# A change to a kernel

A Trainium2 kernel in raw Bass. Each change is traced through the code before it is run; then its result is given, and at the end why.

## The inputs

From the reference program:

~~~python
D_MODEL = 1024
BATCH = 1
SEQ = 2048
DEPTH = 2
DEC_BATCH = 8
DEC_SEQ = 1
PAST_LEN = 4096
PAGE_SIZE = 128
HEAD_DIM = 64
GROUP_W = D_MODEL // 4
CONV_W = GROUP_W
CONV_K = 3
RWKV_W = GROUP_W
RWKV_HEADS = RWKV_W // HEAD_DIM
LORA_W = 64
LORA_A = 64
RWKV_SHIFT_W = 3 * RWKV_W + LORA_W + LORA_A
MLA_HEADS = GROUP_W // HEAD_DIM
Q_RANK = 256
KV_RANK = 128
NOPE_DIM = 64
ROPE_DIM = 32
V_DIM = HEAD_DIM
MLA_W = MLA_HEADS * V_DIM
N_MEM = 256
MEM_HEADS = 4
MEM_W = MEM_HEADS * HEAD_DIM
D_MIX = CONV_W + RWKV_W + MLA_W + MEM_W
IN_SPLITS = (CONV_W, CONV_W, CONV_W, CONV_W, RWKV_SHIFT_W, RWKV_W, Q_RANK, KV_RANK, ROPE_DIM, MLA_W, MEM_W, MEM_W)
D_IN = 4 * CONV_W + RWKV_SHIFT_W + RWKV_W + Q_RANK + KV_RANK + ROPE_DIM + MLA_W + 2 * MEM_W
RWKV_SPLITS = (RWKV_W, RWKV_W, RWKV_W, LORA_W, LORA_A)
Q_BLOCK = 128
RMS_EPS = 1e-6
LNX_EPS = 64e-5
ROPE_BASE = 10000.0
DECAY_SCALE = 0.6065306597
MLA_SCALE = (NOPE_DIM + ROPE_DIM) ** -0.5
NEG_INF = -1e30
~~~

The reference program's inputs, by name, type and shape:

~~~text
x_prompt: float32 [1, 2048, 1024]
x_sample: float32 [8, 1, 1024]
cache_ckv: float32 [2, 320, 128, 128]
cache_krope: float32 [2, 320, 128, 32]
cache_mem_k: float32 [2, 8, 256, 4, 64]
cache_mem_v: float32 [2, 8, 256, 4, 64]
state_conv: float32 [2, 8, 2, 256]
state_rwkv_shift: float32 [2, 8, 896]
state_rwkv: float32 [2, 8, 4, 64, 64]
page_table: int32 [8, 32]
mem_prompt: float32 [1, 256, 1024]
pre_norm_g: float32 [2, 1024]
post_norm_g: float32 [2, 1024]
w_in: float32 [2, 1024, 3360]
w_out: float32 [2, 1024, 1024]
conv_w: float32 [2, 3, 256]
rwkv_mu: float32 [2, 896]
rwkv_w0: float32 [2, 256]
rwkv_w2: float32 [2, 64, 256]
rwkv_a0: float32 [2, 256]
rwkv_a2: float32 [2, 64, 256]
rwkv_k_k: float32 [2, 256]
rwkv_k_a: float32 [2, 256]
rwkv_r_k: float32 [2, 4, 64]
rwkv_lnx_g: float32 [2, 256]
rwkv_lnx_b: float32 [2, 256]
mla_q_norm_g: float32 [2, 256]
mla_w_uq: float32 [2, 256, 384]
mla_kv_norm_g: float32 [2, 128]
mla_w_uk: float32 [2, 128, 4, 64]
mla_w_uv: float32 [2, 128, 4, 64]
mem_norm_g: float32 [2, 1024]
w_mem_k: float32 [2, 1024, 256]
w_mem_v: float32 [2, 1024, 256]
~~~

## The kernel

This version passes the check below. Parts that the changes do not touch are left out, as marked.

~~~python
from contextlib import ExitStack
import concourse.bass as bass
import numpy as np
from concourse import mybir
F32 = mybir.dt.float32
BF16 = mybir.dt.bfloat16
I32 = mybir.dt.int32
ALU = mybir.AluOpType
ACT = mybir.ActivationFunctionType
AX = mybir.AxisListType.X
MULT, ADD, SUB, POW, MAX, MIN = ALU.mult, ALU.add, ALU.subtract, ALU.pow, ALU.max, ALU.min
P = 128
# ... lines 13 to 15 left out
S = 2048
NS = 8
T = 256
# ... lines 19 to 22 left out
NH = 4
PAST, PAGE, NPHYS = 4096, 128, 320
NPG = PAST // PAGE
R, RD, NOPE = 128, 32, 64
# ... lines 27 to 52 left out
CONSTS = [("ident", 128), ("bones", 128), ("ones", 128), ("mgram", 192), ("m1t", 64), ("mlev", 6 * 64),
# ... lines 54 to 62 left out
def constants():
# ... lines 64 to 73 left out
    lev = [(lr // (2 * w) == lq // (2 * w)) & (lr % (2 * w) >= w) & (lq % (2 * w) < w) for w in (1, 2, 4, 8, 16, 32)]
    put("m1t", ((lq // 2 == lr // 2) & (lq % 2 == 1) & (lr % 2 == 0)) * 1.0)
    put("mlev", np.concatenate(lev, 1) * 1.0)
    put("id64", (r % 64 == np.arange(64)[None, :]) * 1.0)
    put("scan", np.broadcast_to((np.arange(T) % C != 0)[None, :] * 1.0, (P, T)))
# ... lines 79 to 83 left out
def rope_tables():
    half = RD // 2
    inv = np.power(np.float32(10000.0), (-np.arange(half, dtype=np.float32) / np.float32(half)))
# ... lines 87 to 107 left out
    def at(self, it, k):
        return it * self.n + (k + self.base)
def build_program(nc, a):
    ctx = ExitStack()
    with ctx:
# ... lines 113 to 157 left out
        XX = sb("XX", [P, NH, 2, P])
# ... lines 159 to 174 left out
        PP = [ctx.enter_context(nc.psum_tensor(f"bank{i}", [P, 512], F32)) for i in range(8)]
# ... lines 176 to 181 left out
        An = [flat3(OO)[:, i * 256:(i + 1) * 256].rearrange("p (h t) -> p h t", h=NH) for i in (0, 1)]
        Om = [flat3(OO)[:, i * 256:(i + 1) * 256].rearrange("p (h t) -> p h t", h=NH) for i in (2, 3)]
# ... lines 184 to 189 left out
        Qs = [flat4(PT)[:, i * 256:(i + 1) * 256].rearrange("p (h t) -> p h t", h=NH) for i in range(2)]
        XI = [flat4(XX)[:, i * 512:(i + 1) * 512].rearrange("p (k h t) -> p k h t", k=2, h=NH) for i in range(2)]
# ... lines 192 to 240 left out
        mlev = K("mlev").rearrange("p (a q) -> p a q", a=6)
        def bc(ap, shape):
            return ap.broadcast_to(shape)
# ... lines 244 to 308 left out
        s_qrd = sig("inverse_first_read", 10)
        s_xx = sig("inverse_second_product", 10)
        s_xxr = sig("inverse_updated", 10)
# ... lines 312 to 402 left out
        def _(sp):
# ... lines 404 to 408 left out
            for l in range(L):
# ... lines 410 to 444 left out
                put(postg[:, :], a["post_norm_g"][sl, :].broadcast_to([P, D]))
# ... lines 446 to 557 left out
        def _(pe):
            def mm(out, lhsT, rhs, start=True, stop=True):
                return pe.matmul(out, lhsT, rhs, start=start, stop=stop, skip_group_check=True)
# ... lines 561 to 613 left out
            def rest(B, n):
                for s in range(B.steps, B.steps + n):
                    if s < 16:
                        tile(B, 17 + s // 8, s % 8, s % 8 + 1)
                    elif s < 24:
                        h, t = (s - 16) // 2, s % 2
                        if s % 4 == 0:
                            pe.wait_ge(s_qn.h, s_qn.at(B.it, 1))
                            pe.wait_ge(s_pa.h, s_pa.at(B.ip, 18 + h // 2))
                        q = mm(PP[6 + h // 2][:, (h % 2) * T:(h % 2 + 1) * T], wuq[:, t, h, :], qd[:, t, :], t == 0, t == 1)
                        if s % 4 == 3:
                            q.then_inc(s_qp.h, 1)
                    elif s < 28:
                        h = s - 24
                        if h == 0:
                            pe.wait_ge(s_qpr.h, s_qpr.at(B.it, 1))
                        q = mm(PP[6][64 * (h % 2):64 * (h % 2) + 64, (h // 2) * T:(h // 2 + 1) * T], wukn[:, h * NOPE:(h + 1) * NOPE], ckr[:, :])
                        if h == 3:
                            q.then_inc(s_ql.h, 1)
                    elif s < 32:
                        j = (s - 28) // 2
                        if s == 28:
                            pe.wait_ge(s_qpr.h, s_qpr.at(B.it, 2))
                            pe.wait_ge(s_krr.h, s_krr.at(B.it, 1))
                        if s % 2 == 0:
                            tr(PP[7][:, j * P:(j + 1) * P], ckr[:, j * P:(j + 1) * P], P)
                        else:
                            q = tr(PP[7][:, T + j * RD:T + (j + 1) * RD], krr[:, j * P:(j + 1) * P], RD)
                        if s == 31:
                            q.then_inc(s_kr.h, 1)
                    elif s < 34:
                        if s == 32:
                            pe.wait_ge(s_qla.h, s_qla.at(B.it, 1))
                        q = mm(PP[6][:, (s - 32) * T:(s - 31) * T], ckr[:, (s - 32) * P:(s - 31) * P], wuv[:, :])
                        if s == 33:
                            q.then_inc(s_kr.h, 1)
                    else:
                        tile(B, 19 + (s - 34) // 8, (s - 34) % 8, (s - 34) % 8 + 1)
                B.steps += n
# ... lines 653 to 666 left out
                                  pr[r0:r0 + 64, 6, 1:1 + B.n])
                last.then_inc(s_lo.h, 1)
            def key_norms(B):
                pe.wait_ge(s_sq.h, s_sq.at(B.it, 1))
                mm(halves(6, B.n), bones, T2[:, :, 0:B.n]).then_inc(s_sqd.h, 1)
            def latent_norms(B):
                pe.wait_ge(s_sq.h, s_sq.at(B.it, 2))
                mm(PP[7][:, 0:B.n], ones, sqn[:, 0, 0:B.n])
                mm(PP[7][:, T:T + B.n], ones, sqn[:, 1, 0:B.n], True, False)
                mm(PP[7][:, T:T + B.n], ones, sqn[:, 2, 0:B.n], False, True).then_inc(s_sqd.h, 1)
            def bonus(B):
                pe.wait_ge(s_sq.h, s_sq.at(B.it, 3))
                mm(halves(3 if B.prompt else 6, B.n), bones, T2[:, :, 0:B.n]).then_inc(s_sqd.h, 1)
            def queries(B):
                n = B.n
                pe.wait_ge(s_qn.h, s_qn.at(B.it, 1))
                pe.wait_ge(s_lor.h, s_lor.at(B.it, 1))
                for h in range(NH):
                    for t in range(2):
                        last = mm(PP[4 + h // 2][:, (h % 2) * T:(h % 2) * T + n], wuq[:, t, h, :],
                                  qd[:, t, 0:n], t == 0, t == 1)
                last.then_inc(s_qp.h, 2)
            def latent_queries(B):
                n = B.n
                pe.wait_ge(s_bor.h, s_bor.at(B.it, 1))
                pe.wait_ge(s_qpr.h, s_qpr.at(B.it, 2))
                pe.wait_ge(s_qlr.h, s_qlr.at(B.l, 1))
                for h in range(NH):
                    last = mm(PP[4 + h // 2][:, (h % 2) * T:(h % 2) * T + n], wukT[:, h, :], Q96[0:NOPE, h, 0:n])
                last.then_inc(s_ql.h, 1)
            def latents(B):
                w = min(B.n, P)
                pe.wait_ge(s_qla.h, s_qla.at(B.it, 1))
                pe.wait_ge(s_krr.h, s_krr.at(B.it, 1))
                for j in range(B.tiles):
                    tr(PP[5][0:w, j * P:j * P + P], ckr[:, j * P:j * P + w], P)
                    last = tr(PP[6][0:w, j * RD:(j + 1) * RD], krr[:, j * P:j * P + w], RD)
                last.then_inc(s_kr.h, 2)
            def rwkv_chunks(B):
                ip = B.ip
                pe.wait_ge(s_pa.h, s_pa.at(ip, 15))
                bonus(B)
                pe.wait_ge(s_rt.h, s_rt.at(B.it, 1))
                def natural(j):
                    if j:
                        pe.wait_ge(s_ntr.h, s_ntr.at(ip, 2))
                        pe.wait_ge(s_anr.h, s_anr.at(ip, 1))
                    for p in range(2):
                        for i, src in enumerate((pr[:, 4 + p, 1 + j * P:1 + (j + 1) * P], Kt[:, p, j * P:(j + 1) * P],
                                                 Bp[:, p, j * P:(j + 1) * P])):
                            tr(PP[4 + p][:, i * P:(i + 1) * P], src, P)
                    for p in range(2):
                        for c in range(2):
                            for h in range(2):
                                o = 3 * P + p * 64
                                last = mm(PP[4 + h][half(c), o:o + 64], KR[half(h), p, j, 0, half(c)], Bp[half(h), p, tok(j, c)])
# ... lines 723 to 728 stand in the diff
                    for p in range(2):
                        for col, src in ((0, Bp), (P, Kt)):
                            for c in range(2):
                                for h in range(2):
                                    last = mm(PP[2 * j + h][half(c), p * T + col:p * T + col + P], src[half(h), p, tok(j, c)],
                                              KR[half(h), p, j, :, half(c)])
                    last.then_inc(s_gr.h, 1)
                def first_product(lev, j):
                    pe.wait_ge(s_om.h, s_om.at(ip, lev * 2 + j + 1))
                    if lev == 0:
                        pe.wait_ge(s_gm.h, s_gm.at(ip, j + 1))
# ... lines 740 to 751 stand in the diff
                                for c in range(2):
                                    o = T + j * P + p * 64
                                    mm(PP[1 + 2 * h][half(c), o:o + 64], gram[j][half(c), 2 * p + h, 1, :],
                                       nats[j][half(c), p, 0, half(h)], j == 0 and p == 0, False)
                def second_product(lev, j):
# ... lines 757 to 770 stand in the diff
                rest(B, 4)
                pe.wait_ge(s_bor.h, s_bor.at(B.it, 1))
                grams(1)
                rest(B, 4)
                natural(1)
                rest(B, 12)
# ... lines 777 to 785 stand in the diff
                for j in range(2):
                    for c in range(2):
                        n = j * 2 + c
                        if n == 0:
                            pe.wait_ge(s_xxr.h, s_xxr.at(ip, 9))
                        else:
                            pe.wait_ge(s_sur.h, s_sur.at(ip, n))
                        for p in range(2):
                            for h in range(2):
                                o = T + j * P + p * 64
                                last = mm(PP[1 + 2 * h][half(c), o:o + 64], KR[half(h), p, j, 0, half(c)], BD[half(h), p, :], False, True)
                        last.then_inc(s_x0.h, 1)
                        if n == 1:
                            pe.wait_ge(s_xxr.h, s_xxr.at(ip, 10))
                        if j:
                            pe.wait_ge(s_yr.h, s_yr.at(ip, c + 1))
                        for p in range(2):
                            for h in range(2):
                                mm(PP[4 + c][half(h), p * 64:(p + 1) * 64], BD[half(h), p, :], KR[half(h), p, j, 1, half(c)], p == 0, False)
                        for p in range(2):
                            for h in range(2):
                                mm(PP[2][half(h), p * 64:(p + 1) * 64], nats[j][half(c), p, 1, half(h)], nats[j][half(c), p, 0, half(h)], p == 0, False)
                        rest(B, 2)
                        pe.wait_ge(s_x0r.h, s_x0r.at(ip, n + 1))
                        for p in range(2):
                            for h in range(2):
                                last = mm(PP[0][half(c), p * P + 64 * h:p * P + 64 * h + 64], XI[j][half(c), 0, 2 * p + h, :], X0[half(c), p, half(h)])
                        last.then_inc(s_sa.h, 1)
                        rest(B, 2)
                        pe.wait_ge(s_sar.h, s_sar.at(ip, n + 1))
                        for p in range(2):
                            for h in range(2):
                                last = mm(PP[2][half(h), p * 64:(p + 1) * 64], nats[j][half(c), p, 2, half(h)], SA[half(c), p, half(h)], False, True)
                        last.then_inc(s_su.h, 1)
                        for p in range(2):
                            for h in range(2):
                                o = PP[4 + c][half(h), p * 64:(p + 1) * 64]
                                mm(o, nats[j][half(c), p, 0, half(h)], gram[j][half(c), 2 * p + h, 2, :], False, False)
                                last = mm(o, SA[half(c), p, half(h)], gram[j][half(c), 2 * p + h, 0, :], False, True)
                        last.then_inc(s_y.h, 1)
                        rest(B, 2)
                rest(B, 82 - B.steps)
            def attention(B, l, m, e):
                n0, n = steps_before(l, m, e), 8 * (m + 1)
                def scores(c):
                    _, kc, p, j, h = chunk_of(c, m)
                    w = chunk_width(B, c, m)
                    mm(PP[score_bank(c)][:, 0:w], Q96[:, 2 * p + h, j * P:(j + 1) * P],
                       keysT[:, 2 * p + h, kc * KC:kc * KC + w]).then_inc(s_as.h, 1)
                def turn(c):
                    pe.wait_ge(s_ae.h, n0 + c + 1)
                    if c >= 2:
                        pe.wait_ge(s_ar[chunk_of(c - 2, m)[4]].h, n0 // 2 + copies_of(c - 2, m) + 1)
                    for i in range(chunk_width(B, c, m) // P):
                        last = tr(PP[2 + c % 2][:, i * P:(i + 1) * P], Sm[:, c % 2, i * P:(i + 1) * P], P)
                    last.then_inc(s_at.h, 1)
                def values(x):
                    c = (2 * (x // (m + 1)) + 1) * (m + 1) + x % (m + 1)
                    _, kc, p, j, _ = chunk_of(c, m)
                    pe.wait_ge(s_ar[0].h, n0 // 2 + x + 1)
                    pe.wait_ge(s_ar[1].h, n0 // 2 + x + 1)
                    even, odd = PTe[(2 * p + j) % 2][x % (m + 1)], PTo[x % 4]
                    k = chunk_width(B, c, m) // P
                    o = slice((2 * p + j) * P, (2 * p + j + 1) * P)
                    for i in range(k):
                        first, final = x % (m + 1) == 0 and i == 0, x % (m + 1) == m and i == k - 1
                        v = vals[:, kc * 4 + i, 2 * p * HD:(2 * p + 2) * HD]
                        mm(PP[4][0:HD, o], v[:, 0:HD], even[:, i // 2, i % 2, :], first, final)
                        last = mm(PP[4][HD:P, o], v[:, HD:P], odd[:, i, :], first, final)
                    last.then_inc(s_av.h, 1)
                pe.wait_ge(s_kvd.h, s_kvd.at(B.it, 1))
                pe.wait_ge(s_krt.h, s_krt.at(B.ip, 2))
                pe.wait_ge(s_pa.h, s_pa.at(B.ip, NTILES - 2))
                pe.wait_ge(s_yr.h, s_yr.at(B.ip, 4))
                for c in range(5):
                    scores(c)
                for c in range(n):
                    turn(c)
# ... lines 864 to 886 left out
            def memory_scores(B, j):
                J = slice(j * P, (j + 1) * P)
                for h in range(2):
                    q = slice(64 * h, 64 * h + 64)
# ... lines 891 to 975 left out
            def decode(n, slot):
# ... lines 977 to 989 left out
                def rotary(half):
                    if half == 0:
# ... lines 992 to 995 left out
                    for i in range(4):
                        last = tr(PP[6][:, i * P:(i + 1) * P], krg[:, (4 * half + i) * P:(4 * half + i + 1) * P], P)
                    last.then_inc(s_dt.h, 1)
                def scores(half):
                    pe.wait_ge(s_dtr.h, s_dtr.at(n, 10 if half else 5))
                    out = [PP[7][32 * j:32 * j + 32, half * P:(half + 1) * P] for j in range(4)]
# ... lines 1002 to 1004 left out
                    for j in range(4):
                        last = mm(out[j], QRz[:, b, :], krT[half][:, j * P:(j + 1) * P], False, True)
# ... lines 1007 to 1041 left out
                elif slot == 7:
                    pe.wait_ge(s_dsr.h, s_dsr.at(n, 1))
                    for half in range(2):
                        last = tr(PP[6][:, half * P:(half + 1) * P], dS[:, half * P:(half + 1) * P], P)
# ... lines 1046 to 1112 left out
        def _(v):
            def drain():
                v.drain()
            def scalars(ap, n):
                return ap.unsqueeze(2).broadcast_to([ap.shape[0], ap.shape[1], n])
# ... lines 1118 to 1140 left out
            def shift(B, a0, a1, seen):
# ... lines 1142 to 1145 left out
                if B.prompt:
                    v.tensor_copy(halo[:, a0:a1], pr[:, a0:a1, n:n + 1].rearrange("p a o -> p (a o)"))
                    v.tensor_tensor(d, pr[:, a0:a1, 0:n], cur, SUB)
                else:
                    v.tensor_copy(raw[:, a0:a1, :], cur)
                    v.tensor_tensor(d, shs[:, a0:a1, 0:n], cur, SUB)
# ... lines 1152 to 1159 left out
            def rwkv_prepare(B):
# ... lines 1161 to 1181 left out
                if B.prompt:
# ... lines 1183 to 1185 left out
                    last = v.tensor_tensor(T3[:, :, :], Ls[:, :, :], sw[:, :, :], SUB)
# ... lines 1187 to 1268 left out
            def rotary(B, part):
                cos, sin = (cs[NOPE:NOPE + RD, i:i + 1, :].broadcast_to([RD, NH, T]) for i in range(2))
# ... lines 1271 to 1277 left out
                v.tensor_scalar(keysT[NOPE:NOPE + RD, :, bass.ds(B.tok, T)], krr[:, :].unsqueeze(1).broadcast_to([RD, NH, T]), 1.0, None, MULT)\
                    .then_inc(s_kvd.h, 1)
            def convolution(B, part):
                if part < 2:
                    convolve(T, [[u[:, p, 0:T], u[:, p, 1:1 + T]] for p in range(2)], (part,))
                    return
                v.tensor_copy(u[:, :, 0:2], u[:, :, T:T + 2])
                seen_tiles(B, 19)
                v.tensor_tensor(mix[:, 0:2, :], mix[:, 0:2, :], T3[:, :, :], MULT)
                v.wait_ge(s_ge.h, s_ge.at(B.ip, 1))
                v.scalar_tensor_tensor(sw[:, :, :], sw[:, :, :], 1.0, aa[:, :, :], ADD, MULT)
                drain()
                v.scalar_tensor_tensor(mix[:, 0:2, :], mix[:, 0:2, :], 0.5, sw[:, :, :], MULT, MULT)
            def gate(B, i, g):
                x = mix[:, 2 + 2 * i:4 + 2 * i, :]
                v.wait_ge(s_ge.h, s_ge.at(B.ip, i + 2))
                v.scalar_tensor_tensor(x, g[:, :, :], 1.0, x, ADD, MULT)
            def rotate_queries(B):
                n = B.n
                cos, sin = (cs[0:RD, i:i + 1, 0:n].broadcast_to([RD, NH, n]) for i in range(2))
                v.wait_ge(s_qp.h, s_qp.at(B.it, 2))
                tmp, qs = OT[0:RD, :, 0:n], qr[0:RD, :, 0:n]
                for i in range(2):
                    H = slice(2 * i, 2 * i + 2)
                    q = [PP[4 + i][a0:a0 + RD, :].rearrange("p (a t) -> p a t", a=2)[:, :, 0:n] for a0 in (NOPE, NOPE + RD)]
                    v.tensor_tensor(qs[:, H, :], q[0], cos[:, H, :], MULT)
                    v.tensor_tensor(tmp[:, H, :], q[1], sin[:, H, :], MULT)
                drain()
                v.tensor_tensor(qr2[:, :, :], qs, tmp, ADD).then_inc(s_qlr.h, 1)
            def rotate_keys(B):
                n = B.n
                v.wait_ge(s_cs.h, s_cs.at(B.it, 32))
                v.tensor_tensor(krp[:, 0:n], krp[:, 0:n], cs[0:RD, 1, 0:n], MULT)
                v.tensor_tensor(krr[:, 0:n], krr[:, 0:n], cs[0:RD, 0, 0:n], MULT)
                drain()
                v.tensor_tensor(krr[:, 0:n], krr[:, 0:n], krp[:, 0:n], ADD).then_inc(s_krr.h, 1)
            def store_latents(B):
                v.wait_ge(s_kr.h, s_kr.at(B.it, 1))
                v.tensor_copy(st[:, 47:48], st[:, 46:47]).then_inc(s_kvd.h, 1)
                drain()
            def rwkv_chunks(B):
                ip = B.ip
                def level_block(lev, j):
                    if lev:
                        v.wait_ge(s_q.h, s_q.at(ip, (lev - 1) * 2 + j + 1))
                    v.tensor_tensor(Om[j], An[j], mlev[:, lev + 1:lev + 2, :].broadcast_to([P, NH, 64]), MULT).then_inc(s_om.h, 1)
                for j in range(2):
                    v.wait_ge(s_gr.h, s_gr.at(ip, j + 1))
                    for h in range(2):
                        g4 = PP[2 * j + h][:, :].rearrange("p (a k t) -> p a k t", a=2, k=4)
                        v.tensor_tensor(XI[j][:, 0, h:h + 3:2, :], g4[:, :, 0, :], K("m1t").unsqueeze(1).broadcast_to([P, 2, 64]), MULT)
                        last = v.tensor_tensor(gram[j][:, h:h + 3:2, :, :], g4[:, :, 1:4, :],
                                               mgram.unsqueeze(1).broadcast_to([P, 2, 3, 64]), MULT)
                    last.then_inc(s_gm.h, 1)
                    if j == 0:
                        bonus(B)
                    v.wait_ge(s_ntr.h, s_ntr.at(ip, 2 * j + 2))
                    for h in range(2):
# ... lines 1336 to 1342 stand in the diff
                    level_block(0, j)
                    if j == 0:
                        convolution_input(B)
                        latents(B)
                for lev in range(5):
                    if lev < 4:
                        for j in range(2):
                            level_block(lev + 1, j)
                    if lev < 2:
                        convolution(B, lev)
                    elif lev < 4:
# ... lines 1354 to 1362 stand in the diff
                        Q = slice(64 * c, 64 * c + 64)
                        n = j * 2 + c
                        t = j * P + c * 64 + 63
                        v.tensor_tensor(Sd[:, :, :], BD[:, :, :], eP[:, :, t:t + 1].broadcast_to([P, 2, HD]), MULT)
                        v.wait_ge(s_x0.h, s_x0.at(ip, n + 1))
                        for h in range(2):
                            o = T + j * P
                            last = v.tensor_copy(X0[Q, :, 64 * h:64 * h + 64], PP[1 + 2 * h][Q, o:o + P].rearrange("p (a t) -> p a t", a=2))
                        last.then_inc(s_x0r.h, 1)
                        if n == 1:
                            convolution(B, 2)
                        elif n == 3:
                            gate(B, 0, Ls)
                        v.wait_ge(s_sa.h, s_sa.at(ip, n + 1))
                        v.tensor_scalar(SA[Q, :, :], PP[0][Q, 0:T].rearrange("p (a t) -> p a t", a=2), -1.0, None, MULT).then_inc(s_sar.h, 1)
                        drain()
                        v.wait_ge(s_su.h, s_su.at(ip, n + 1))
                        for p in range(2):
                            last = v.scalar_tensor_tensor(BD[:, p, :], PP[2][:, p * HD:(p + 1) * HD], eP[:, p, t:t + 1], Sd[:, p, :], MULT, ADD)
                        last.then_inc(s_sur.h, 1)
                        drain()
            def centre(B):
                n = B.n
                y = yy[:, :, 0:n]
                v.wait_ge(s_lm.h, s_lm.at(B.it, 1))
                v.scalar_tensor_tensor(y, halves(2, n), -1.0 / HD, y, MULT, ADD)
                drain()
                if B.prompt:
                    v.wait_ge(s_av.h, pairs_done(B) + s_av.base)
                v.tensor_tensor(T2[:, :, 0:n], y, y, MULT).then_inc(s_lc.h, 1)
            def variance(B):
                n = B.n
                v.wait_ge(s_lv.h, s_lv.at(B.it, 1))
                v.tensor_scalar(T1[:, :, 0:n], halves(2, n), 1.0 / HD, LN_EPS, MULT, ADD).then_inc(s_rw.h, 1)
            def rwkv_finish(B):
                n = B.n
                y, t = yy[:, :, 0:n], T1[:, :, 0:n]
                v.wait_ge(s_rd.h, s_rd.at(B.it, 2))
                v.reciprocal(t, t)
                drain()
                v.tensor_tensor(y, y, t, MULT)
                drain()
                for p in range(2):
                    v.tensor_scalar(yy[:, p, 0:n], yy[:, p, 0:n], V("lg", p), V("lb", p), MULT, ADD)
                drain()
                v.tensor_tensor(y, y, bon[:, :, 0:n], ADD)
                drain()
                v.scalar_tensor_tensor(mx(B)[:, 2:4, 0:n], mx(B)[:, 2:4, 0:n], 0.5, y, MULT, MULT).then_inc(s_lvr.h, 1)
            def attention(B, l, m, e):
                n0, n = steps_before(l, m, e), 8 * (m + 1)
                def masked_max(c):
                    row, kc, _, _, _ = chunk_of(c, m)
                    w, bank = chunk_width(B, c, m), PP[score_bank(c)]
                    v.wait_ge(s_as.h, n0 + c + 1)
                    if kc == m:
                        v.tensor_tensor(bank[:, w - P:w], bank[:, w - P:w], fmask[:, :], ADD)
# ... lines 1419 to 1466 left out
            def residual(B):
# ... lines 1468 to 1470 left out
                for j in range(B.tiles):
# ... lines 1472 to 1477 left out
                    for i in range(2):
                        q = slice(i * 512, (i + 1) * 512)
# ... lines 1480 to 1487 left out
            def spread(vec3, sig_out, l, i):
# ... lines 1489 to 1491 left out
                for a_ in range(2):
                    last = v.tensor_tensor(e4[:, :, a_, :], vec3[:, a_, :].unsqueeze(2).broadcast_to([P, NS, 64]),
                                           K("id64").unsqueeze(1).broadcast_to([P, NS, 64]), MULT)
                last.then_inc(sig_out.h, 1)
            def sample_rwkv(l):
# ... lines 1497 to 1501 left out
                for i in range(5):
# ... lines 1503 to 1505 left out
                    for q in range(2):
# ... lines 1507 to 1516 left out
                        elif i == 2:
                            v.tensor_tensor(w_, rows, scalars(sab[:, 8 * q:8 * q + 8], 64), MULT)
                            drain()
                            v.tensor_tensor(SD[:, 8 * q:8 * q + 8, :], SD[:, 8 * q:8 * q + 8, :], w_, SUB)
                        elif i == 3:
                            for b in range(4):
                                vb = pr[:, 4:6, 1 + 4 * q + b:2 + 4 * q + b].broadcast_to([P, 2, 64])
# ... lines 1524 to 1536 left out
            def sample_queries(l):
# ... lines 1538 to 1540 left out
                v.tensor_tensor(f(T1f[:, 0:32]), ql[:, :, 0:n], ckr[:, 0:n].unsqueeze(1).broadcast_to([P, NH, n]), MULT)
                v.tensor_tensor(f(T3f[0:RD, 0:32]), qr2[:, :, 0:n], krr[:, 0:n].unsqueeze(1).broadcast_to([RD, NH, n]), MULT)\
# ... lines 1543 to 1549 left out
            def decode_operands(n):
                b = n % NS
                v.tensor_copy(QLd, ql[:, :, b].unsqueeze(1).broadcast_to([P, 4, NH]))
                v.tensor_tensor(X0[:, :, :], smq[:, :, b:b + 1].broadcast_to([P, 2, P]), ident.unsqueeze(1).broadcast_to([P, 2, P]), MULT)\
                    .then_inc(s_qe.h, 1)
            def decode_memory_scores(n):
                v.wait_ge(s_dml.h, s_dml.at(n, 32))
                v.wait_ge(s_qbr.h, s_qbr.at(n, 1))
                v.tensor_tensor(dmt, dmk[:, :, :], flat3(SA).unsqueeze(1).broadcast_to([P, 2, 256]), MULT)
# ... lines 1559 to 1569 left out
            def decode_shift(n):
# ... lines 1571 to 1577 left out
                v.tensor_tensor(sd[:, 32:36], sns[:, b, :], PP[7][:, 400:404], SUB)
                v.tensor_tensor(sd[:, 40:48].rearrange("p (t h) -> p t h", t=2), sd[:, 64:72].rearrange("p (t h) -> p t h", t=2),
                                PP[7][:, 404:408].unsqueeze(1).broadcast_to([P, 2, NH]), SUB).then_inc(s_dm2.h, 1)
            def decode_finish(n):
# ... lines 1582 to 1584 left out
                v.tensor_tensor(fin[:, 4:8], sd[:, 48:52], sck[:, b:b + 1].broadcast_to([P, NH]), MULT)
# ... lines 1586 to 1594 left out
            def sample_memory(l):
                v.reciprocal(msum[:, :, :, :].rearrange("p b a h -> p (b a h)"), msum[:, :, :, :].rearrange("p b a h -> p (b a h)"))
                drain()
                for h in range(2):
                    H = slice(64 * h, 64 * h + 64)
# ... lines 1600 to 1701 left out
        def _(act):
# ... lines 1703 to 1709 left out
            for l in range(L):
# ... lines 1711 to 1739 left out
                def tile_cols(j):
                    return slice(j * P, (j + 1) * P)
                def take_tile(B, t, o):
# ... lines 1743 to 1745 left out
                    if B.ns:
                        act.activation(sproj[0:f, t, :], PP[bank][0:f, T:T + NS], ACT.Copy)
                    if f == 64:
                        act.activation(krp[:, :], PP[bank][RD:2 * RD, 0:T], ACT.Copy)
                    act.activation(o, PP[bank][0:o.shape[0], 0:T], ACT.Copy).then_inc(s_pa.h, 1)
                def begin(B):
# ... lines 1752 to 1754 left out
                    def take(name):
                        for t, (g, i, c, f) in enumerate(TILES):
# ... lines 1757 to 1768 left out
                            else:
                                if f == 64:
                                    act.activation(krp[:, 0:n], sproj[RD:2 * RD, t, :], ACT.Copy)
                                act.activation(o, sproj[0:o.shape[0], t, :], ACT.Copy).then_inc(s_pas.h, 1)
# ... lines 1773 to 1798 left out
                    else:
                        last = act.activation(eN[:, :, 0:n], Ls[:, :, 0:n], ACT.Copy)
# ... lines 1801 to 1809 left out
                    for i in range(2):
                        last = act.activation(Q96[0:NOPE, 2 * i:2 * i + 2, 0:n], halves(4 + i, n, NOPE), ACT.Copy)
                    last.then_inc(s_qpr.h, 2)
                    act.wait_ge(s_ql.h, s_ql.at(it, 1))
                    for i in range(2):
                        last = act.activation(ql[:, 2 * i:2 * i + 2, :], halves(4 + i, n), ACT.Copy)
# ... lines 1816 to 1819 left out
                    act.activation(cko[0:n, :], PP[5][0:n, 0:P], ACT.Copy)
                    act.activation(kro[0:n, 0, :], PP[6][0:n, 0:RD], ACT.Copy).then_inc(s_coe.h, 1)
# ... lines 1822 to 1824 left out
                def decode(n, t):
                    def keys(g, order):
                        act.wait_ge(s_dt.h, s_dt.at(n, order))
                        act.activation(kTs[g % 4], PP[4 + g % 2][:, :], ACT.Copy).then_inc(s_dtr.h, 1)
                    def rotary(half, order):
                        act.wait_ge(s_dt.h, s_dt.at(n, order))
                        act.activation(krT[half], PP[6][:, :], ACT.Copy).then_inc(s_dtr.h, 1)
# ... lines 1832 to 1837 left out
                    elif t == 3:
                        rotary(0, 5)
                        act.wait_ge(s_qb.h, s_qb.at(n, 1))
                        act.activation(flat3(SA), PP[7][:, 0:256], ACT.Copy).then_inc(s_qbr.h, 1)
                    elif t == 5:
                        act.wait_ge(s_ds.h, s_ds.at(n, 1))
                        keys(4, 6)
                        keys(5, 7)
                        rotary(1, 8)
                        keys(6, 9)
                        keys(7, 10)
                    elif t == 6:
                        act.wait_ge(s_ds.h, s_ds.at(n, 2))
                        act.activation(dS, PP[7][:, 0:2 * P], ACT.Copy).then_inc(s_dsr.h, 1)
                    elif t == 9:
                        act.wait_ge(s_dm2.h, s_dm2.at(n, 1))
                        sc = PP[6][:, 0:2 * P].rearrange("p (g x) -> p g x", x=32)
                        pb = Pb.rearrange("p (g c h) -> p g c h", g=8, h=NH)
                        for h in range(NH):
                            act.activation(pb[:, :, :, h], sc[:, :, h:16:NH], ACT.Exp, bias=sd[:, 28 + h:29 + h], scale=MLA_SCALE,
                                           accum_out=sd[:, 52 + h:53 + h])
                        act.activation(sd[:, 48:52], sd[:, 32:36], ACT.Exp, scale=MLA_SCALE)
                        act.activation(sd[:, 56:64], sd[:, 40:48], ACT.Exp, scale=MEM_SCALE).then_inc(s_dxe.h, 1)
                    elif t == 10:
                        act.wait_ge(s_dv.h, s_dv.at(n, 1))
                        for j in range(4):
                            last = act.activation(dav4[32 * j:32 * j + NH, :], PP[7][32 * j:32 * j + NH, 256:384], ACT.Copy)
                        last.then_inc(s_dvc.h, 1)
                def finish(B):
                    it, w = B.ot, min(B.n, P)
                    act.wait_ge(s_wou.h, s_wou.at(it, KD))
                    for j in range(B.tiles):
                        for i in range(2):
                            last = act.activation(junk[0:w, (2 * j + i) * 512:(2 * j + i + 1) * 512], PP[4 + 2 * j + i][0:w, :], ACT.Square,
                                                  accum_out=st[0:w, 8 + 2 * j + i:9 + 2 * j + i])
                    last.then_inc(s_os.h, 1)
                    if not B.prompt:
                        act.wait_ge(s_of.h, s_of.at(it, 1))
                        act.dma_start(xres[sn, S:S + NS, :].rearrange("a p d -> p (a d)"), xin[0:NS, 0, :]).then_inc(s_od.h, 16)
                def variance_root(B):
                    act.wait_ge(s_rw.h, s_rw.at(B.it, 2))
                    act.activation(T1[:, :, 0:B.n], T1[:, :, 0:B.n], ACT.Sqrt).then_inc(s_rd.h, 1)
                def block(B, m, e):
                    ip = B.ip
                    begin(B)
                    take_tile(B, 15, u[:, 0, 2:2 + T])
                    take_tile(B, 16, u[:, 1, 2:2 + T])
                    def natural(j):
                        act.wait_ge(s_nt.h, s_nt.at(ip, j + 1))
                        for p in range(2):
                            act.activation(nats[j][:, p, :, :], PP[4 + p][:, 0:3 * P].rearrange("p (a t) -> p a t", t=P), ACT.Copy).then_inc(s_ntr.h, 1)
                    def queries(i):
                        act.wait_ge(s_qp.h, s_qp.at(B.it, i + 1))
                        H = slice(2 * i, 2 * i + 2)
                        x = PP[6 + i][:, :].rearrange("p (a t) -> p a t", a=2)
                        act.activation(Q96[0:NOPE, H, :], x[0:NOPE], ACT.Copy)
                        act.activation(qr[NOPE:NOPE + RD, H, :], x[NOPE:NOPE + RD], ACT.Copy)
                        act.activation(Q96[NOPE:NOPE + RD, H, :], x[NOPE + RD:P], ACT.Copy).then_inc(s_qpr.h, 1)
                    def level(lev):
                        for j in range(2):
# ... lines 1898 to 1904 stand in the diff
                            act.wait_ge(s_cv.h, s_cv.at(ip, 1))
                        act.activation(yy[:, :, n * 64:(n + 1) * 64], PP[4 + n % 2][:, 0:P].rearrange("p (a t) -> p a t", a=2), ACT.Copy).then_inc(s_yr.h, 1)
                    def gate(x, g):
                        act.drain()
                        act.activation(g[:, :, :], x, ACT.Tanh, scale=0.5).then_inc(s_ge.h, 1)
                    natural(0)
                    take_tile(B, 17, mix[:, 0, :])
                    natural(1)
                    take_tile(B, 18, mix[:, 1, :])
                    if B.block == 1:
                        act.wait_ge(s_sts.h, s_sts.at(l, s_sts.n))
                    queries(0)
                    level(0)
                    queries(1)
                    level(1)
                    act.wait_ge(s_ql.h, s_ql.at(B.it, 1))
                    for h in range(2):
                        last = act.activation(keysT[0:NOPE, h:h + 3:2, bass.ds(B.tok, T)],
                                              PP[6][64 * h:64 * h + 64, :].rearrange("p (a t) -> p a t", a=2), ACT.Copy)
                    last.then_inc(s_qla.h, 1)
                    act.wait_ge(s_kr.h, s_kr.at(B.it, 1))
                    act.wait_ge(s_co.h, s_co.at(B.it, 0))
                    act.activation(ckvN, PP[7][:, 0:T].rearrange("p (a t) -> p a t", a=2), ACT.Copy)
                    act.activation(kro[:, :, :], PP[7][:, T:T + 2 * RD].rearrange("p (a t) -> p a t", a=2), ACT.Copy).then_inc(s_krt.h, 1)
                    act.wait_ge(s_krt.h, s_krt.at(ip, 1))
                    for out, src in ((a["ckv"], ckvN), (a["krope"], kro[:, :, :])):
                        act.dma_start(out[sl, bass.ds(B.tok, T), :].rearrange("a (t p) c -> p (a t) c", p=P), src).then_inc(s_co.h, 16)
                    level(2)
                    act.wait_ge(s_kr.h, s_kr.at(B.it, 2))
                    act.activation(vals[:, bass.ds(B.block * 2, 2), :], PP[6][:, :].rearrange("p (a t) -> p a t", a=2), ACT.Copy).then_inc(s_krt.h, 1)
                    level(3)
                    take_tile(B, 19, aa[:, 0, :])
                    level(4)
                    take_tile(B, 20, aa[:, 1, :])
                    gate(aa[:, :, :], sw)
                    if B.turns:
                        sum_squares(B.px + 1)
                    rwkv_out(0)
                    take_tile(B, 21, mix[:, 2, :])
                    rwkv_out(1)
                    take_tile(B, 22, mix[:, 3, :])
                    gate(mix[:, 2:4, :], Ls)
                    rwkv_out(2)
                    if B.turns:
                        act.wait_ge(s_sur.h, s_sur.at(ip, 2))
                        normalise(B.px + 1, 0)
                    rwkv_out(3)
                    take_tile(B, 23, mix[:, 4, :])
                    take_tile(B, 24, mix[:, 5, :])
                    gate(mix[:, 4:6, :], Kt)
                    n0 = steps_before(l, m, e)
                    def probs(c):
                        row, kc, _, _, _ = chunk_of(c, m)
                        w = chunk_width(B, c, m)
                        act.wait_ge(s_an.h, s_an.at(ip, row + 1))
                        if c >= 2:
# ... lines 1961 to 1963 left out
                    def take(c):
# ... lines 1965 to 1967 left out
                        if h:
                            if x >= 4:
                                act.wait_ge(s_av.h, n0 // 2 + x - 3 + s_av.base)
                            act.activation(PTo[x % 4][:, 0:k, :], PP[2 + c % 2][:, 0:k * P].rearrange("p (a t) -> p a t", a=k), ACT.Copy)\
# ... lines 1972 to 1976 left out
                        if k == 1:
                            last = act.activation(o[:, 0, 0, :], PP[2 + c % 2][:, 0:P], ACT.Copy)
                        elif k == 3:
                            act.activation(o[:, 0, :, :], q[:, 0:2, :], ACT.Copy)
                            last = act.activation(o[:, 1, 0, :], q[:, 2, :], ACT.Copy)
                        else:
                            last = act.activation(o[:, 0:k // 2, :, :], q.rearrange("p (a b) t -> p a b t", b=2), ACT.Copy)
# ... lines 1984 to 1997 left out
                    for j in range(2):
                        act.wait_ge(s_mt.h, s_mt.at(ip, j + 1))
                        for q in range(2):
                            last = act.activation(PTm[j][:, q, :, :], PP[6 * j + q][:, :].rearrange("p (a t) -> p a t", a=4), ACT.Copy)
# ... lines 2002 to 2036 left out
                take_h(px, 0, slice(T, T + NS), 2)
# ... lines 2038 to 2046 left out
        def _(pool):
# ... lines 2048 to 2059 left out
            def root(want, done, it, n, ap, k=1):
                pool.wait_ge(want.h, want.at(it, n))
                half = mhalf[0:ap.shape[0], :]
                if len(ap.shape) == 3:
                    half = half.unsqueeze(2)
                pool.tensor_tensor(ap, ap, half.broadcast_to(list(ap.shape)), POW).then_inc(done.h, k)
# ... lines 2066 to 2140 left out
~~~

## The check

Each version is built for the chip and then run in the instruction-level simulator with its race detector on. The run must end, and the outputs must be finite and agree with the reference within bounds. A version can fail by a data race, a semaphore race, a deadlock, NaN or inf, wrong values, a read of memory that it has not written, or a refusal by the build. The simulator fills memory that was never written with NaN and refuses most reads of bytes that still belong to an earlier tile.

## Change 1, to the kernel above

~~~diff
--- before.py
+++ after.py
@@ -723,6 +723,8 @@
                     last.then_inc(s_nt.h, 1)
                 def half(i):
                     return slice(64 * i, 64 * i + 64)
+                def crossed(q, c):
+                    return 1 - c if q >= 2 else c
                 def tok(j, c):
                     return slice(j * P + 64 * c, j * P + 64 * c + 64)
                 def grams(j):
@@ -740,12 +742,14 @@
                         pe.wait_ge(s_grr.h, s_grr.at(ip, j + 1))
                     else:
                         pe.wait_ge(s_xxr.h, s_xxr.at(ip, (lev - 1) * 2 + j + 1))
-                    for q in range(NH):
+                    for q in (0, 2, 1, 3):
                         for c in range(2):
-                            last = mm(PP[2 * j][half(c), q * 64:(q + 1) * 64], Om[j][half(c), q, :], XI[j][half(c), 0, q, :])
+                            o = PP[2 * j + q // 2][half(crossed(q, c)), (q % 2) * 64:(q % 2 + 1) * 64]
+                            last = mm(o, Om[j][half(c), q, :], XI[j][half(c), 0, q, :])
                     last.then_inc(s_q.h, 1)
                 def values_of_chunks():
                     pe.wait_ge(s_ntr.h, s_ntr.at(ip, 4))
+                    pe.wait_ge(s_qrd.h, s_qrd.at(ip, 10))
                     for j in range(2):
                         for p in range(2):
                             for h in range(2):
@@ -757,14 +761,17 @@
                     pe.wait_ge(s_qrd.h, s_qrd.at(ip, lev * 2 + j + 1))
                     if lev == 0:
                         pe.wait_ge(s_anr.h, s_anr.at(ip, j + 1))
-                    for q in range(NH):
-                        for c in range(2):
-                            o = PP[4 + j][half(c), q * P:(q + 1) * P]
-                            last = mm(o[:, 0:64], XI[j][half(c), 1, q, :], Qs[j][half(c), q, :])
+                    for pair in ((0, 2), (1, 3)):
+                        for q in pair:
+                            for c in range(2):
+                                x, t = half(crossed(q, c)), (q % 2) * 64
+                                o = PP[2 * j][half(c), T + t:T + t + 64] if q >= 2 else PP[4 + j][half(c), t:t + 64]
+                                last = mm(o, XI[j][x, 1, q, :], Qs[j][x, q, :])
                         if lev < 4:
-                            for c in range(2):
-                                o = PP[4 + j][half(c), q * P:(q + 1) * P]
-                                last = mm(o[:, 64:P], Qs[j][half(c), q, :], XI[j][half(c), 1, q, :])
+                            for q in pair:
+                                for c in range(2):
+                                    x = half(crossed(q, c))
+                                    last = mm(PP[4 + j][x, T + q * 64:T + (q + 1) * 64], Qs[j][x, q, :], XI[j][x, 1, q, :])
                     last.then_inc(s_xx.h, 1)
                 natural(0)
                 grams(0)
@@ -777,9 +784,9 @@
                 for lev in range(5):
                     first_product(lev, 0)
                     first_product(lev, 1)
-                    if lev == 0:
+                    rest(B, 3)
+                    if lev == 4:
                         values_of_chunks()
-                    rest(B, 3)
                     second_product(lev, 0)
                     second_product(lev, 1)
                     rest(B, 3)
@@ -1336,7 +1343,10 @@
                         last = v.tensor_copy(An[j][:, h:h + 3:2, :], PP[4 + h][:, 3 * P:4 * P].rearrange("p (a t) -> p a t", a=2))
                     last.then_inc(s_anr.h, 1)
                     drain()
-                    v.tensor_tensor(XI[j][:, 1, :, :], An[j], mlev[:, 0:1, :].broadcast_to([P, NH, 64]), MULT)
+                    v.tensor_tensor(XI[j][:, 1, 0:2, :], An[j][:, 0:2, :], mlev[:, 0:1, :].broadcast_to([P, 2, 64]), MULT)
+                    for c in range(2):
+                        Q, X = slice(64 * c, 64 * c + 64), slice(64 - 64 * c, 128 - 64 * c)
+                        v.tensor_tensor(XI[j][X, 1, 2:4, :], An[j][Q, 2:4, :], mlev[Q, 0:1, :].broadcast_to([64, 2, 64]), MULT)
                     drain()
                     xi = XI[j].rearrange("p k h t -> p (k h) t")
                     v.tensor_tensor(xi, K("id64").unsqueeze(1).broadcast_to([P, 2 * NH, 64]), xi, SUB).then_inc(s_grr.h, 1)
@@ -1354,9 +1364,12 @@
                         rotary(B, lev - 2)
                     for j in range(2):
                         v.wait_ge(s_xx.h, s_xx.at(ip, lev * 2 + j + 1))
-                        k = 2 if lev < 4 else 1
-                        d = PP[4 + j][:, :].rearrange("p (h k t) -> p k h t", h=NH, k=2)[:, 0:k, :, :]
-                        v.tensor_tensor(XI[j][:, 0:k, :, :], XI[j][:, 0:k, :, :], d, SUB).then_inc(s_xxr.h, 1)
+                        d = PP[4 + j][:, :].rearrange("p (h t) -> p h t", t=64)
+                        if lev < 4:
+                            v.tensor_tensor(XI[j][:, 1, :, :], XI[j][:, 1, :, :], d[:, 4:8, :], SUB)
+                        v.tensor_tensor(XI[j][:, 0, 0:2, :], XI[j][:, 0, 0:2, :], d[:, 0:2, :], SUB)
+                        d = PP[2 * j][:, T:T + P].rearrange("p (h t) -> p h t", t=64)
+                        v.tensor_tensor(XI[j][:, 0, 2:4, :], XI[j][:, 0, 2:4, :], d, SUB).then_inc(s_xxr.h, 1)
                     drain()
                 for j in range(2):
                     for c in range(2):
@@ -1898,7 +1911,8 @@
                             act.wait_ge(s_q.h, s_q.at(ip, lev * 2 + j + 1))
                             if lev:
                                 act.wait_ge(s_xx.h, s_xx.at(ip, (lev - 1) * 2 + j + 1))
-                            act.activation(Qs[j], PP[2 * j][:, 0:T].rearrange("p (a t) -> p a t", t=64), ACT.Copy).then_inc(s_qrd.h, 1)
+                            act.activation(Qs[j][:, 0:2, :], PP[2 * j][:, 0:P].rearrange("p (a t) -> p a t", t=64), ACT.Copy)
+                            act.activation(Qs[j][:, 2:4, :], PP[2 * j + 1][:, 0:P].rearrange("p (a t) -> p a t", t=64), ACT.Copy).then_inc(s_qrd.h, 1)
                     def rwkv_out(n):
                         act.wait_ge(s_y.h, s_y.at(ip, n + 1))
                         if n == 0:
~~~

### Trace

1. Hunks in diff order.
 - Helper `crossed(q, c)`: returns 1-c for heads q = 2, 3, otherwise c.
 - `first_product`: heads 0 and 1 go to bank 2j. Heads 2 and 3 go to bank 2j+1, in the opposite partition half. Columns are 0:128 of each.
 - `values_of_chunks`: gains a wait on `s_qrd` value 10.
 - `second_product`: X results of heads 0 and 1 go to `PP[4 + j]` columns 0:128, and those of heads 2 and 3 to `PP[2 * j]` columns 256:384. The transposed results go to `PP[4 + j]` columns 256:512.
 - Loop: `values_of_chunks()` moves from level 0 to level 4, after `rest(B, 3)`.
 - Vector init: `XI[j][:,1,2:4]` is written with its halves swapped.
 - Vector update: two or three subtractions, the last one reading `PP[2 * j][:, T:T + P]`.
 - Scalar `level`: two copies, from banks 2j and 2j+1, into `Qs[j]`.

2. Values of the inverse, head 2, chunk 0. `first_product` contracts `Om[half(0),2]` with `XI[half(0),0,2]` and writes bank 2j+1, half 1, columns 0:64. The scalar copy leaves `Qs[j][half(1),2]` holding chunk 0. In `second_product`, c=0 gives x=half(1); `XI[x,1,2]` must hold chunk 0, and the init writes `XI[X,1,2:4]` from `An[Q,2:4]` with Q=0:64, X=64:128. The output goes to half(0) of bank 2j, matching the natural `XI[:,0,2]`. The transposed product stays on x, matching the swapped `XI[:,1,2]`. Head 0 stays diagonal throughout. The identity `id64` depends on r % 64, so both halves agree. The update maps `d[:,4:8]` to columns 256:512, and `PP[2j]` 256:384 to heads 2 and 3. The numbers are right.

3. Are the operands legal? The vector init reads An and mlev both from Q and writes X at partition 0 or 64. The two inputs share a quadrant start. The matmuls with row half and column half different resemble the existing `PP[4 + h][half(c), ...]` from `KR[half(h), ...]`. Nothing there would be refused.

4. Do different row tiles meet in one bank and quadrant? In `first_product`, bank 2j always has row half equal to column half, and bank 2j+1 always has them opposite. In `second_product`, `PP[4+j]` is diagonal and `PP[2j]` opposite. Inside the levels the diagonal writes of `PP[2j]` come from `first_product`, separated by the `s_q`, `s_qrd` chain before and the `s_xxr` wait after. Inside the levels it is closed by those waits.

5. Does moving `values_of_chunks` lose its `s_ntr` 4 wait before `second_product(0, 0)` overwrites `PP[4]`? `first_product(0, 1)` precedes it on the PE queue and waits `s_grr` 2. The vector queue increments that after `v.wait_ge(s_ntr.h, s_ntr.at(ip, 4))` at j=1, and after its own reads of `PP[4 + h]`. So the order holds through the vector engine.

6. Banks 1 and 3. Had the values been left at level 0, a later start=True matmul would clear the written bits of their group. At level 4 they come after the last `first_product`, and `s_qrd` 10 means the scalar copies out of both banks are done. The next matmuls there are the `False, True` ones of the chunk loop, and no start=True falls between on the printed lines. Good.

7. Can that new wait deadlock? `s_qrd` 10 needs scalar `level(4)`, whose `s_q` 10 is incremented earlier on PE. Before it stands `take_tile(B, 19)`, whose steps are 34 to 41. PE steps after the printed rests are 4+4+12=20, plus 6 per level: 44 after level 3 if the count begins at 0. The start count is not printed, but a larger one only helps. Tile 19 is issued. No cycle appears.

8. Reuse inside the levels. The next `first_product(lev+1, j)` waits `s_xxr` lev*2+j+1, which sits on the subtraction reading `PP[2j]`; the earlier subtractions precede it on the vector FIFO. `second_product(lev, j)` waits `s_qrd`, after both scalar reads. First trip, level 0: `s_anr`, `s_grr` and `s_gm` cover the Gram reads of banks 2j and 2j+1. Middle trip, level 2, j=1: `s_xxr` 4 before the first product, `s_qrd` 6 before the second. These hold.

9. Last trip, level 4, j=1: the vector waits `s_xx` 10, subtracts from `PP[5]`, then reads `PP[2][:, 256:384]` and raises `s_xxr` 10. This read of bank 2 is new; only the scalar copies read it in the levels before. What holds back the next PE write to bank 2? In the chunk loop at n=0 PE does `pe.wait_ge(s_xxr.h, s_xxr.at(ip, 9))`, which covers j=0 only. It then issues four matmuls to banks 1 and 3, four to `PP[4]`, and then `mm(PP[2][half(h), p * 64:(p + 1) * 64], nats[j][half(c), p, 1, half(h)], ...)`. The wait for 10 stands under `if n == 1:`, and `s_x0r` 1 is waited only after those writes.

10. Could anything else order them? The `rest(B, 3)` after the second products covers steps 47 to 49, tile 20, whose waits (left out) belong to the projection; the printed waits give no tie to `s_xxr` 10. `s_qrd` 10 concerns scalar reads. So PE may write `PP[2]` columns 0:128, all four quadrants, while the vector reads columns 256:384 of the same quadrants. The bytes are disjoint, but the Trainium skill's PSUM page states that accesses by two engines to one bank and quadrant collide even at disjoint columns, and must be guarded by bank.

11. Is the overlap real in time? After `s_xxr` 9 the vector has two short PSUM subtractions for j=1, the second on bank 2. PE meanwhile has eight small matmuls before bank 2. Both arrive within a few hundred nanoseconds of each other, so overlap is likely, and unordered on every schedule.

12. `PP[0]` at n=0 is written after `s_x0r` 1, behind both updates on the vector queue; `PP[5]` at n=1 follows `s_xxr` 10. Those are covered. The arithmetic closes. The fault to be met first is bank 2: the n=0 state-update matmul against the vector's last inverse update. The forecast is a PSUM bank race; a pass would need a check that looks only at overlapping bytes.

Verdict before the run: it fails with a data race (chance of passing: 12 in 100).

### Result

The version failed with a data race.

~~~text
PsumBankConflict: PSUM bank conflict (core 0): PE WRITE(bank2) and the earlier DVE READ(bank2) both use PSUM bank 2, partitions 0-31, and nothing orders them: the earlier instruction is DVE instruction #151 and engine PE is only synchronized with DVE instructions through #149.
Prior Instruction I-21622 : DVE TensorTensor out=[dt.float32@XX_set+640:[[1024, 128], [1, 128]]] in=[dt.float32@XX_set+640:[[1024, 128], [1, 128]], dt.float32@bank2_set+256:[[512, 128], [1, 128]]] op=AluOpType.subtract  update:S[inverse_updated]++1
Current Instruction I-1801 :  PE Matmult out=[dt.float32@bank2_set:[[512, 64], [1, 64]]] in=[dt.float32@nat_set:[[768, 64], [1, 64]], dt.float32@nat_set+128:[[768, 64], [1, 64]]] start_tensor_calc=True stop_tensor_calc=False tile_size=(64, 64) tile_position=(0, 0) 
~~~

## Trying a fix

Step 9 found this: DVE #151 is the final level's bank2_set+256 subtraction raising inverse_updated; PE I-1801 writes bank2 columns 0:64 at n=0, knowing DVE only through #149. PE needs `s_xxr` 10 before that write, so the existing n=1 wait moves to n=0.

~~~diff
--- before.py
+++ after.py
@@ -803,5 +803,5 @@
                                 last = mm(PP[1 + 2 * h][half(c), o:o + 64], KR[half(h), p, j, 0, half(c)], BD[half(h), p, :], False, True)
                         last.then_inc(s_x0.h, 1)
-                        if n == 1:
+                        if n == 0:
                             pe.wait_ge(s_xxr.h, s_xxr.at(ip, 10))
                         if j:
~~~

The wait for 10 now precedes the first `PP[2]` write, and its place on the PE queue also covers `PP[5]` and `XI[1]` at n=1. The vector needs only `s_xx` 10 beyond what 9 required, already issued by PE, so no cycle appears. Banks 1 and 3 stay behind `s_qrd` 10. The remaining risk is a fault hidden later, in left-out lines or in the swapped halves' values. Chance of passing: 88 in 100.

The patched version passed the check.

The run confirms the moved wait orders the pair, in the simulator only, not on a chip. The patch cures the fault and keeps the change whole. It gives up one small overlap: at n=0 the four `PP[4]` matmuls now wait for `s_xxr` 10 as well, though 9 already covered that bank. The same wait placed just before the `PP[2]` matmuls at n=0 would leave those four behind 9 alone. In the chunk loop `XI[1]` is first read at n=2, not at n=1 as written before the run; that read and the n=1 write of `PP[5]` stay covered through PE's queue.

## Why change 1 failed

The Trainium skill's PSUM page decides it: a TensorE write and a VectorE access to one bank and quadrant collide even at disjoint columns. A chip would raise `PSUM_COLLISION` and could return wrong data if they overlap in time. Before the change, the wait for 10 at n=1 sufficed: the updates read only `PP[4 + j]`, and `s_qrd` 10 in `second_product(4, 1)` covered the scalar read of bank 2.

The trace in hindsight. The forecast was right. Steps 9 and 10 decided it, and what they say of the wait and the bank holds: the wait at n=0 "covers j=0 only", and bank and quadrant count, not bytes. Step 9's "only the scalar copies read it in the levels before" is true only of the kernel before the change; in the changed one the vector reads bank 2 at each level for j=1. The recounts hold: 8 PE matmuls precede `PP[2]`, 44 rest steps pass by the end of level 3, and steps 47 to 49 belong to tile 20. Step 10 rests on a rest counter that starts at 0, which is not printed, and on left-out tile waits; step 7 allows for a larger start. Step 11's "few hundred nanoseconds" is a guess. The pass of the patched version bears out steps 2, 6 and 7 for the simulator: same layout, values placement and `s_qrd` wait. Step 12 names no second fault.

To carry over. When a change adds an engine's access to a PSUM bank and quadrant, find the accesses to that bank and quadrant by other engines before and after it, and check that each is ordered with it, even where the columns are disjoint.
